# A change to a kernel

A Trainium2 kernel in Tile. Each change is traced through the code before it is run; then its result is given, and at the end why.

## The inputs

From the reference program:

~~~python
D_MODEL = 1024
BATCH = 1
SEQ = 2048
DEPTH = 1
N_MEM = 256
MLA_HEADS = 4
MLA_NOPE = 128
MLA_ROPE = 64
MLA_V = 128
Q_LORA_RANK = 384
KV_LORA_RANK = 256
Q_BLOCK = 128
ROPE_THETA = 10000.0
GDN_HEADS = 4
GDN_DK = 128
GDN_DV = 128
GDN_CONV = 4
GDN_CHUNK = 64
MEM_HEADS = 4
MEM_DH = 128
D_MIX = MLA_HEADS * MLA_V + GDN_HEADS * GDN_DV + MEM_HEADS * MEM_DH
GDN_QKV = 2 * GDN_HEADS * GDN_DK + GDN_HEADS * GDN_DV
IN_SPLITS = (Q_LORA_RANK, KV_LORA_RANK, MLA_ROPE, GDN_QKV, GDN_HEADS, GDN_HEADS, MEM_HEADS * MEM_DH, D_MIX)
D_IN = sum(IN_SPLITS)
EPS = 1e-6
kernel_name = 'hybrid_mla_gdn_memory_parallel_heads'
_drawn_inputs = setup_inputs
def setup_inputs(seed: int = 0) -> dict:
    key = jax.random.key(seed)
    ks = jax.random.split(key, 20)
    f32 = jnp.float32
    def normal(k, shape, scale):
        return jax.random.normal(k, shape, f32) * scale
    def gain(k, shape):
        return 1.0 + 0.02 * jax.random.normal(k, shape, f32)
    x = normal(ks[0], (BATCH, SEQ, D_MODEL), 1.0)
    mem = normal(ks[1], (BATCH, N_MEM, D_MODEL), 1.0)
    positions = (jax.random.randint(ks[2], (BATCH, 1), 0, 4096) + jnp.arange(SEQ)[None, :]).astype(jnp.int32)
    norm_in = gain(ks[3], (DEPTH, D_MODEL))
    w_in = normal(ks[4], (DEPTH, D_MODEL, D_IN), D_MODEL ** -0.5)
    q_a_norm = gain(ks[5], (DEPTH, Q_LORA_RANK))
    w_q_b = normal(ks[6], (DEPTH, Q_LORA_RANK, MLA_HEADS * (MLA_NOPE + MLA_ROPE)), Q_LORA_RANK ** -0.5)
    kv_a_norm = gain(ks[7], (DEPTH, KV_LORA_RANK))
    w_kv_b = normal(ks[8], (DEPTH, KV_LORA_RANK, MLA_HEADS * (MLA_NOPE + MLA_V)), KV_LORA_RANK ** -0.5)
    gdn_conv = normal(ks[9], (DEPTH, GDN_CONV, GDN_QKV), GDN_CONV ** -0.5)
    gdn_a_log = jnp.log(jax.random.uniform(ks[10], (DEPTH, GDN_HEADS), f32, minval=1.0, maxval=16.0))
    dt = jnp.exp(jax.random.uniform(ks[11], (DEPTH, GDN_HEADS), f32, minval=math.log(1e-3), maxval=math.log(1e-1)))
    gdn_dt_bias = dt + jnp.log(-jnp.expm1(-dt))
    gdn_norm = gain(ks[12], (DEPTH, GDN_DV))
    mem_norm = gain(ks[13], (DEPTH, D_MODEL))
    w_mem_kv = normal(ks[14], (DEPTH, D_MODEL, 2 * MEM_HEADS * MEM_DH), D_MODEL ** -0.5)
    w_out = normal(ks[15], (DEPTH, D_MIX, D_MODEL), D_MIX ** -0.5)
    norm_final = gain(ks[16], (D_MODEL,))
    return {'x': x, 'mem': mem, 'positions': positions, 'norm_in': norm_in, 'w_in': w_in,
            'q_a_norm': q_a_norm, 'w_q_b': w_q_b, 'kv_a_norm': kv_a_norm, 'w_kv_b': w_kv_b,
            'gdn_conv': gdn_conv, 'gdn_a_log': gdn_a_log, 'gdn_dt_bias': gdn_dt_bias,
            'gdn_norm': gdn_norm, 'mem_norm': mem_norm, 'w_mem_kv': w_mem_kv, 'w_out': w_out,
            'norm_final': norm_final}
def setup_inputs(seed=0):
    import zlib
    import numpy as np
    out = dict(_drawn_inputs(seed))
    spreads = {}
    factors = {'norm_in': 5.627,
     'q_a_norm': 8.0,
     'kv_a_norm': 8.0,
     'gdn_norm': 8.0,
     'mem_norm': 8.0,
     'norm_final': 2.86}
    for name, (base, spread) in spreads.items():
        noise = np.random.default_rng([zlib.crc32(name.encode()), seed]).standard_normal(out[name].shape)
        drawn = base * np.exp(spread * noise) if base else spread * noise
        out[name] = __import__('jax').numpy.asarray(drawn.astype(out[name].dtype))
    for name, factor in factors.items():
        out[name] = (out[name] * factor).astype(out[name].dtype)
    return out
~~~

## The kernel

This version passes the check below. Parts that the changes do not touch are left out, as marked.

~~~python
import math
from contextlib import ExitStack
import numpy as np
import concourse.bass as bass
import concourse.tile as tile
from concourse import mybir
from concourse.masks import make_identity
from concourse._compat import with_exitstack
F32 = mybir.dt.float32
F32R = mybir.dt.float32r
I32 = mybir.dt.int32
AF = mybir.ActivationFunctionType
# ... lines 13 to 16 left out
P = 128
S = 2048
D = 1024
KT = D // P
HALF = 1024
NH = 4
CK = 128
NCK = HALF // CK
# ... lines 25 to 30 left out
FIRST = 4
# ... lines 32 to 36 left out
CONV = 4
# ... lines 38 to 44 left out
def _pi_parts():
    two_pi = 2.0 * math.pi
    parts = []
    rest = two_pi
    for _ in range(3):
# ... lines 50 to 56 left out
def hybrid_layer(ctx, tc, a, out):
    nc = tc.nc
    V, A, G, PE = nc.vector, nc.scalar, nc.gpsimd, nc.tensor
    def raw(t):
        return t.bitcast(F32) if t.dtype == F32R else t
    def dma(out, in_):
        nc.sync.dma_start(out=raw(out), in_=raw(in_))
    const = ctx.enter_context(tc.tile_pool(name="const", bufs=1))
    dram = ctx.enter_context(tc.tile_pool(name="dram", bufs=1, space=DRAM))
    def dt(name, shape, dtype=F32):
# ... lines 67 to 75 stand in the diff
    tsys = [[dt(f"tsys{i}_{h}", [32, 32, 32]) for h in range(NH)] for i in range(2)]
    craw_d = {n: [[dt(f"craw{n}_{i}_{b}", [P, 512]) for b in range(4)] for i in range(n)] for n in (2, 3)}
    krr_d = [dt(f"krr{b}", [64, 512]) for b in range(4)]
    qn_d = [[dt(f"qn{h}_{b}", [2, P, 512]) for b in range(4)] for h in range(NH)]
    qr_d = [dt(f"qr{b}", [2, NH * 32, 2, 512]) for b in range(4)]
    kn_d = [[dt(f"kn{h}_{b}", [2, P, 512]) for b in range(4)] for h in range(NH)]
    kr_d = [dt(f"kr{b}", [2, 32, 2, 512]) for b in range(4)]
    v_d = [dt(f"v{b}", [2, 4, P, 512]) for b in range(4)]
    mq_d = [[dt(f"mq{h}_{b}", [2, P, 512]) for b in range(4)] for h in range(NH)]
# ... lines 85 to 88 left out
    ident = const.tile([P, P], F32, name="ident")
    make_identity(nc, ident)
    ones = const.tile([P, P], F32R, name="ones")
    eps = const.tile([P, 1], F32, name="eps")
    V.memset(eps, EPS)
    eps4 = const.tile([P, 1], F32, name="eps4")
    V.memset(eps4, 4.0 * EPS)
    halfpi = const.tile([P, 1], F32, name="halfpi")
    V.memset(halfpi, math.pi / 2)
    neg = const.tile([P, P], F32, name="neg")
# ... lines 99 to 107 stand in the diff
        deferred.append((t, a[name]))
        return t
    g_in = cload("norm_in", [P, KT])
    g_q = cload("q_a_norm", [P, 3])
    g_kv = cload("kv_a_norm", [P, 2])
    g_gdn = cload("gdn_norm", [P, 1])
    g_mem = cload("mem_norm", [P, KT])
    taps = cload("gdn_conv", [P, 12, 4])
# ... lines 116 to 153 left out
        return max(arrival(x, "PE") for x in tiles)
# ... lines 155 to 178 left out
        src = args[2] if op == "matmul" else args[1]
# ... lines 180 to 197 left out
    V, A, G, PE = (Timed(nc.vector, "DVE", dve_cost), Timed(nc.scalar, "ACT", act_cost),
                   Timed(nc.gpsimd, "POOL", pool_cost), Timed(nc.tensor, "PE", pe_cost))
    late = []
    def dma(out, in_, awaited=True):
        touch(in_, out)
        t = max(arrival(in_, "SP"), used.get(out.tensor.name, 0.0), floor.get(out.tensor.name, 0.0))
        if t > max(T["PE"], T["SP"]) + DEFER:
            late.append((t, out, in_))
            t += 1125 + free(out) * out.shape[0] * 4 / 360
            wrote(out, "SP", t + 700)
            if awaited:
                step_end[0] = max(step_end[0], t + 900)
        else:
            issue(t, out, in_, awaited)
    def issue(t, out, in_, awaited):
# ... lines 213 to 218 left out
        if awaited:
# ... lines 220 to 230 left out
        PE.matmul(ps, lh, rh, start=first, stop=False)
        PE.matmul(ps, lh, rl, start=False, stop=False)
        PE.matmul(ps, ll, rh, start=False, stop=last)
    bg = []
    POLL = 600.0
    def spawn(gen):
        bg.append([T["PE"], gen])
# ... lines 238 to 247 left out
    def idle():
        assert bg and T["PE"] < 3e6, (avail, done, bg)
        T["PE"] = max(T["PE"], min(i[0] for i in bg))
        pump()
    avail = {}
    done = {}
    def can(**need):
        return all(avail[k] >= n for k, n in need.items())
    def grab(**need):
        assert can(**need)
        for k, n in need.items():
            avail[k] -= n
    def take(**need):
        while not can(**need):
            yield POLL
        grab(**need)
    def give(**need):
        for k, n in need.items():
            avail[k] += n
    pool = ctx.enter_context(tc.tile_pool(name="sb", bufs=1))
    class Rings:
        @staticmethod
        def tile(shape, dtype, name, tag, bufs):
            n = rings.setdefault(tag, [])
            old = n[-bufs] if len(n) >= bufs else None
            flush(lambda x: old in (x[1].tensor.name, x[2].tensor.name))
            t = pool.tile(shape, dtype, name=name, tag=tag, bufs=bufs)
            floor[t.tensor.name] = used.get(old, 0.0)
            n.append(t.tensor.name)
# ... lines 277 to 283 stand in the diff
        t = pp.tile(list(shape), dtype, name=name, tag=tag, bufs=PS[tag])
        floor[t.tensor.name] = psum_free(tag)
        rings[tag].append(t.tensor.name)
        return t
# ... lines 288 to 296 stand in the diff
        return psum(name, "mm")
    def psg(name):
        return psum(name, "g")
    def inverse_rms(ss, n, tag="rc", bufs=2):
        m = ss.shape[1]
        rc = sb.tile([P, 3, 4], F32R, name="rc", tag=tag, bufs=bufs)
        r, hi, lo = raw(rc[:, 0, 0:m]), rc[:, 1, 0:m], rc[:, 2, 0:m]
        A.activation(r, ss, AF.Sqrt, bias=eps, scale=1.0 / n)
        V.reciprocal(r, r)
        V.tensor_copy(hi, r)
        V.tensor_tensor(lo, r, hi, op=ALU.subtract)
        return hi, lo
    def spread(parts):
        m = parts[0].shape[1]
        dgs = []
        for part in parts:
            dgs.append(t2("dg", (P, m, P), F32R))
            V.tensor_tensor(dgs[-1], ident.unsqueeze(1).broadcast_to([P, m, P]),
                            raw(part).unsqueeze(2).broadcast_to([P, m, P]), op=ALU.mult)
        yield 0
        rb = psg("rb")
        for i, dg in enumerate(dgs):
            PE.matmul(rb[:, :m * P], ones, dg, start=i == 0, stop=i == 1)
        return rb
    def row_of(parts):
        rb = yield from spread(parts)
        width = parts[0].shape[1] * P
        r = t2("rstd", (P, width))
        A.copy(r, rb[:, :width])
        yield 0
        return r
    def rstd_of(acc, n):
        m = acc.shape[1] // P
        ps = psg("sq")
        for c in range(m):
            PE.transpose(ps[:, c * P:(c + 1) * P], acc[:, c * P:(c + 1) * P], ident)
        ss = sb.tile([P, 4], F32, name="xss", tag="xss", bufs=2)
        V.tensor_reduce(ss[:, 0:m], ps.rearrange("p (c t) -> p c t", t=P)[:, 0:m, :], axis=AX.X, op=ALU.add)
        parts = inverse_rms(ss[:, 0:m], n)
        yield 0
        return (yield from row_of(parts))
    def token_sums(rows, n):
        ss = sb.tile([P, 4], F32, name="xss", tag="xss", bufs=2)
        for j in range(n):
            A.activation(rows[j], rows[j], AF.Square, accum_out=ss[:, j:j + 1])
            if j % 2:
                yield 0
        return ss[:, 0:n]
    def sumsq(xs, width=512):
# ... lines 346 to 352 left out
    def trig_tables():
        parts = _pi_parts()
        magic = 1.5 * 2.0**23
        for b in range(2):
            bs = slice(b * HALF, (b + 1) * HALF)
# ... lines 358 to 379 left out
            dma(out=trig[0, :, bs], in_=ang)
            yield 0
            give(page=3)
        done["trig"] = True
    def evac_split(ps, dst, n=512):
        hi = t2("ehi", (P, n), F32R)
        lo = t2("elo", (P, n), F32R)
        A.copy(hi, ps)
        V.tensor_tensor(lo, ps, hi, op=ALU.subtract)
# ... lines 389 to 408 stand in the diff
            ss = sb.tile([P, 4], F32, name="xss", tag="xss", bufs=2)
            for j in range(4):
                yield from take(page=1)
                row = page("xrow")
                dma(out=row, in_=a["x"][(b * 4 + j) * P:(b * 4 + j + 1) * P, :])
                yield 0
                A.activation(row, row, AF.Square, accum_out=ss[:, j:j + 1])
                give(page=1)
# ... lines 417 to 430 stand in the diff
        w = sb.tile([P, 512], F32, name="wr", tag="wr", bufs=2)
        dma(out=w, in_=a["w_in"][m, :, kh * 512:(kh + 1) * 512])
        return w
    def w_split(w):
        wh = sb.tile([P, 512], F32R, name="wh", tag="wh", bufs=3)
        copy(wh, w)
        wl = sb.tile([P, 512], F32R, name="wl", tag="wl", bufs=3)
        lesser("wl").tensor_tensor(wl, w, wh, op=ALU.subtract)
        return wh, wl
    def copy(out, in_):
        if max(T["ACT"], T["PE"]) <= max(T["DVE"], T["PE"]) + CBIAS:
            A.copy(out, in_)
        else:
            V.tensor_copy(out, in_)
# ... lines 445 to 457 left out
        ps = {}
        for kh in range(2):
            yield (job, kh, blocks, ps)
    def run_unit(unit, w):
        job, kh, blocks, ps = unit
        wh, wl = w
        for b in blocks:
            if kh == 0:
                ps[b] = psm("ip")
            hh, hl, _ = H[b]
# ... lines 468 to 476 left out
    def stream(src):
        loaded, split = [], []
        src = iter(src)
# ... lines 480 to 497 left out
        while True:
# ... lines 499 to 508 left out
            u, w = split.pop(0)
# ... lines 510 to 513 left out
            run_unit(u, w)
    inv = [sb.tile([P, 8, P], F32, name=f"inv{i}", tag="page", bufs=16) for i in range(2)]
    for t in inv:
        nc.gpsimd.memset(t, 0.0)
# ... lines 518 to 524 stand in the diff
    def key_rope(hf, b):
        c0 = hf * HALF + b * 512
        while "trig" not in done:
            yield POLL
        yield from take(t2=3)
        kr, cs, sn = t2("kr"), t2("cs"), t2("sn")
        dma(out=kr[0:64], in_=krr_d[hf * 2 + b])
        dma(out=cs, in_=trig[0, :, c0:c0 + 512])
        dma(out=sn, in_=trig[1, :, c0:c0 + 512])
# ... lines 534 to 541 left out
        hi = cs.bitcast(F32R)
        A.copy(hi[0:64], tA[0:64])
        lo = sn.bitcast(F32R)
# ... lines 545 to 548 left out
        give(t2=3)
        done[("kr", hf * 2 + b)] = True
    def token_scalars(hf, res):
        yield from take(page=1)
# ... lines 553 to 555 left out
        at, bt, z, z2, pl, gc = (tk(i) for i in range(6))
        dma(out=at, in_=ab[hf, 0:4].rearrange("h (c t) -> (h c) t", t=P))
        dma(out=bt, in_=ab[hf, 4:8].rearrange("h (c t) -> (h c) t", t=P))
# ... lines 559 to 561 left out
        V.tensor_scalar(bt, bt, 1.0, None, op0=ALU.add)
        V.reciprocal(bt, bt)
        V.tensor_scalar(at, at, dtb, None, op0=ALU.add)
        V.tensor_scalar(z, at, -1.0, None, op0=ALU.mult)
        V.tensor_tensor(z, z, at, op=ALU.min)
        A.activation(z, z, AF.Exp)
        V.tensor_scalar(z2, z, 2.0, None, op0=ALU.add)
        V.reciprocal(z2, z2)
        V.tensor_tensor(z, z, z2, op=ALU.mult)
        V.tensor_tensor(z2, z, z, op=ALU.mult)
# ... lines 572 to 575 left out
        V.scalar_tensor_tensor(pl, pl, 1.0, z, op0=ALU.add, op1=ALU.mult)
        V.tensor_scalar(at, at, 0.0, None, op0=ALU.max)
        V.scalar_tensor_tensor(at, pl, 2.0, at, op0=ALU.mult, op1=ALU.add)
# ... lines 579 to 581 left out
        V.tensor_scalar(at, at, ea, None, op0=ALU.mult)
        V.memset(pl, 0.0)
        V.tensor_tensor_scan(gc, at, pl, 0.0, op0=ALU.add, op1=ALU.add)
        yield 0
        eg, rem, ce, hb = z, z2, pl, at
        A.activation(eg, gc, AF.Exp)
# ... lines 588 to 604 stand in the diff
        def rest(b, raw, yb):
            for j in range(3):
                V.scalar_tensor_tensor(yb, raw[:, j:j + 512], taps[:, i, j:j + 1], yb,
                                       op0=ALU.mult, op1=ALU.add)
                if j % 2:
                    yield 0
            th = raw[:, 0:512]
            A.activation(th, yb, AF.Tanh, scale=0.5)
            yield 0
            V.scalar_tensor_tensor(yb, th, 1.0, yb, op0=ALU.add, op1=ALU.mult)
            give(x2=1)
            if i >= 8:
                dma(out=gv_d[i - 8][hf * 2 + b], in_=yb)
                if b == 1:
                    give(page=1)
            yield 0
            done[("conv", hf, i, b)] = True
        def consume(b, ps):
# ... lines 623 to 638 stand in the diff
                yield POLL
            ps = psg("sq")
            for c in range(4):
                cs = slice(c * P, (c + 1) * P)
                PE.transpose(ps[:, cs], src[:, b * 512 + c * P:b * 512 + (c + 1) * P], ident)
            for c in range(4):
                cs = slice(c * P, (c + 1) * P)
                A.activation(ps[:, cs], ps[:, cs], AF.Square, accum_out=sums[:, i * 4 + c:i * 4 + c + 1])
            yield 0
# ... lines 648 to 662 stand in the diff
            t = x2(name)
# ... lines 664 to 695 stand in the diff
                ps = psg("kk")
                for c in range(2):
                    cc = c2 * 2 + c
                    PE.matmul(ps[:, c * 256:(c + 1) * 256], k[:, b * 512 + cc * P:b * 512 + (cc + 1) * P],
                              kq[:, cc, :, :], start=True, stop=True)
                o = b * 4 + c2 * 2
                ps4 = ps.rearrange("p (c i t) -> p c i t", c=2, i=2)
                dec = gr3[:, c2 * 2:c2 * 2 + 2, :]
# ... lines 704 to 706 left out
                dma(out=at_d[hf][h][:, o * P:(o + 2) * P], in_=atm.rearrange("p c t -> p (c t)"), awaited=False)
                if b == 0 and c2 == 1:
                    gr = decay_row(1)
                yield 0
        give(A=1)
        done["rows"] = done.get("rows", 0) + 1
        for bk in range(4):
            bs = slice(bk * 32, bk * 32 + 32)
            dma(out=lsys[hf][h].rearrange("(c b) (j i) -> b j c i", b=4, j=32)[bk], in_=LT[bs, :, bs])
        yield from take(lt=1)
# ... lines 717 to 719 left out
        dma(out=X, in_=a["eye4"])
# ... lines 721 to 734 left out
        yield from take(TT=1)
        yield 0
        give(lt=1)
        done["solves"] = done.get("solves", 0) + 1
        TT = inv[h % 2]
        for bk in range(4):
            bs = slice(bk * 32, bk * 32 + 32)
            dma(out=TT[bs, :, bs], in_=tsys[hf][h].rearrange("(c b) j i -> b j c i", b=4)[bk])
        yield from take(t2=1)
        yield 0
        for n in (32, 64):
# ... lines 746 to 751 left out
            for o, lo, hi in pairs:
                for i in range(n // 32):
                    for j in range(i, n // 32):
                        src, dst = slice(o + i * 32, o + i * 32 + 32), slice(o + j * 32, o + j * 32 + 32)
# ... lines 756 to 776 left out
        give(t2=1, LT=1)
        while not all(done.get(("conv", hf, 8 + h, b)) for b in range(2)):
            yield POLL
        yield from take(scan=1, P2=1)
        oT = q
        def v_load(c):
            v = t2("gv")
            dma(out=v, in_=gv_d[h][hf * 2 + c // 4])
            aT = sb.tile([P, 4, P], F32, name="aT", tag="m2", bufs=9)
            dma(out=aT.rearrange("p c t -> p (c t)"), in_=at_d[hf][h][:, c * P:c * P + 512])
            return v, aT
        yield from take(t2=1)
# ... lines 789 to 802 stand in the diff
                aT = nxt_a
                if c == 0:
                    v, nxt_a = v_load(4)
                else:
# ... lines 807 to 819 stand in the diff
            PE.matmul(pa[:, 128:256], TT[:, c, :], r, start=True, stop=True)
            A.copy(vn, pa[:, 128:256])
            yield 0
            PE.matmul(pa[:, 256:384], kt[:, c % 4, :], vn, start=True, stop=True)
            V.scalar_tensor_tensor(s1, s0, el[:, cl:cl + 1], pa[:, 256:384], op0=ALU.mult, op1=ALU.add)
            t = step_end[0]
            PE.matmul(po, q[:, tsl], s0, start=True, stop=False)
            PE.matmul(po, aT[:, c % 4, :], vn, start=False, stop=True)
            A.copy(oT[:, tsl], po)
# ... lines 829 to 835 stand in the diff
            for c in range(4):
                A.activation(sq[:, c * P:(c + 1) * P], oT[:, b * 512 + c * P:b * 512 + (c + 1) * P], AF.Square,
                             accum_out=ro[:, b * 4 + c:b * 4 + c + 1])
            give(t2=1)
            yield 0
        A.activation(ro, ro, AF.Sqrt, bias=eps, scale=1.0 / P)
        V.reciprocal(ro, ro)
# ... lines 843 to 861 left out
        give(page=1)
        done[("gdn", hf)] = done.get(("gdn", hf), 0) + 1
    def small_weights(srcs):
        def load(src):
            w = sb.tile([P, src.shape[1]], F32, name="bw", tag="m2", bufs=9)
            dma(out=w, in_=src, awaited=False)
            return w
        def split(w):
            n = w.shape[1]
            wh = sb.tile([P, n], F32R, name="bwh", tag="m2", bufs=9)
            copy(wh, w)
            wl = sb.tile([P, n], F32R, name="bwl", tag="m2", bufs=9)
            lesser("bwl").tensor_tensor(wl, w, wh, op=ALU.subtract)
            return wh, wl
        w = load(srcs[0])
        yield 2800
        cur = split(w)
        w = load(srcs[1])
        yield 0
        for i in range(len(srcs)):
# ... lines 882 to 887 left out
            cur = nxt
    def low_rank(hf, n, gain, srcs, use):
        yield from take(page=2 * n)
        hs, ls = ([[], []] for _ in range(2))
# ... lines 892 to 911 left out
        yield from take(bw=1)
# ... lines 913 to 920 left out
        give(bw=1)
        for b in range(2):
            done[("rank", n, hf * 2 + b)] = True
        give(page=2 * n)
    def q_use():
# ... lines 926 to 932 left out
        def use(hf, t, hs, ls, wh, wl):
# ... lines 934 to 943 left out
            for b in range(2):
# ... lines 945 to 959 left out
                for i, (o, hi) in enumerate(((tA, cs.bitcast(F32R)), (tC, sn.bitcast(F32R)))):
# ... lines 961 to 963 left out
                    for part, t_ in enumerate((hi, lo)):
                        dma(out=qr_d[hf * 2 + b][part, :, i, :], in_=t_, awaited=False)
# ... lines 966 to 968 left out
    def kv_use():
        def use(hf, t, hs, ls, wh, wl):
            for b in range(2):
# ... lines 972 to 980 left out
                for c2 in range(2):
# ... lines 982 to 993 left out
                    for i, t_ in enumerate((hi, lo)):
                        dma(out=v_d[hf * 2 + b][i, c2 * 2:c2 * 2 + 2, :, n0:n0 + 256].rearrange("c p n -> p c n"),
                            in_=t_, awaited=False)
                    yield 0
        return use
    def mem_proj():
        yield from take(page=4, bw=1)
        rows = [page("mrow") for _ in range(2)]
# ... lines 1002 to 1004 left out
        ss = yield from token_sums(rows, 2)
        parts = inverse_rms(ss, D)
        yield from take(t2=3)
# ... lines 1008 to 1028 left out
        give(t2=3)
# ... lines 1030 to 1032 left out
        ps = None
        for w in small_weights(srcs):
# ... lines 1035 to 1037 left out
            wh, wl = w
# ... lines 1039 to 1048 left out
            else:
                c, kq = divmod(i - 8, 4)
# ... lines 1051 to 1065 left out
        give(bw=1, page=4)
        done["mem"] = True
    def m2(name, shape=(P, 512), dtype=F32):
        return sb.tile(list(shape), dtype, name=name, tag="m2", bufs=9)
    def two_k(name, dtype=F32R):
        while True:
# ... lines 1072 to 1078 stand in the diff
        while not all(done.get(e) for e in events):
            yield POLL
    kv = {}
    kr, kr_tags = {}, []
    qs_ = {}
    mem = {}
    cm = []
    def causal_mask():
        t, _ = yield from two_k("cmask", F32)
# ... lines 1088 to 1091 left out
    def kv_loader():
        for h in range(NH):
            for c in range(4):
                yield from until(("rank", 2, c), ("kr", c))
                yield from take(kv=4)
                for i in range(2):
                    t, k = yield from two_k("kn")
                    dma(out=t, in_=kn_d[h][c][i], awaited=False)
                    kv[h, c, i] = t, k
                if h == 0:
                    for part in range(2):
                        t, k = yield from two_k("kr")
                        src = kr_d[c][part].rearrange("r i t -> (r i) t")
                        dma(out=t[0:64], in_=src, awaited=False)
                        if part == 0:
                            dma(out=t[64:128], in_=src, awaited=False)
                        kr[c, part] = t
                        kr_tags.append(k)
                for i in range(2):
                    t, k = yield from two_k("vn")
                    t4 = t.rearrange("p (c d) -> p c d", d=P)
                    dma(out=t4, in_=v_d[c][i, :, :, h * P:(h + 1) * P].rearrange("c p d -> p c d"), awaited=False)
                    kv[h, c, 2 + i] = t4, k
    def mem_loader():
        while done.get("rows", 0) < 8 or "mem" not in done or ("rank", 3, 3) not in done:
            yield POLL
        yield from take(page=4)
        for i in range(2):
            t = page("mkp").bitcast(F32R).rearrange("p (h m) -> p h m", h=NH)
            dma(out=t, in_=mk_d[i].rearrange("p (h m) -> p h m", h=NH), awaited=False)
            u = page("mvp").bitcast(F32R).rearrange("p (b d) -> p b d", b=2)
            dma(out=u, in_=mv_d[i].rearrange("b p d -> p b d"), awaited=False)
            mem[i] = t, u
    def q_load(kind, h, gq):
        yield from take(q=1)
# ... lines 1127 to 1131 left out
        src = (qn_d if kind == "mla" else mq_d)[h][b]
        dma(out=t, in_=src[:, :, o:o + 256].rearrange("i p t -> p i t"), awaited=False)
        ks = [k]
        r = None
        if kind == "mla":
            r, k = yield from two_k("qr")
            for part in range(2):
                dma(out=r[part * 64:(part + 1) * 64, 0:256],
                    in_=qr_d[b][part, h * 32:(h + 1) * 32, :, o:o + 256].rearrange("r i t -> (r i) t"),
                    awaited=False)
# ... lines 1142 to 1144 left out
        give(q=1)
# ... lines 1146 to 1148 left out
        return sb.tile([P, n], F32, name=name, tag=name, bufs=bufs)
    scale = (128 + 64) ** -0.5
# ... lines 1151 to 1176 left out
    def apply_values(prob, nkb, vh, vl, diag, t, c0):
        yield from take(**{"av" + str(int(diag)): 1, "P2": 1})
        gt = sb.tile([P, 512], F32, name="gt", tag="wr", bufs=2)[:, 0:256]
        dma(out=gt, in_=gate_d[t][c0 // 512][:, c0 % 512:c0 % 512 + 256], awaited=False)
# ... lines 1181 to 1190 left out
            th = sb.tile([P, 2, 256], F32R, name="th", tag="wh", bufs=3)
# ... lines 1192 to 1204 left out
        cur = [transposes(0)]
# ... lines 1206 to 1226 left out
        dma(out=mix_d[c0 // 512][o:o + 2, :, t, :].rearrange("c p t -> p c t"),
            in_=gt.rearrange("p (c t) -> p c t", t=P), awaited=False)
# ... lines 1229 to 1311 left out
        V.tensor_reduce(m, ps, axis=AX.X, op=ALU.max)
# ... lines 1313 to 1324 left out
        hs = slice(h * P, (h + 1) * P)
# ... lines 1326 to 1338 left out
    def mem_scores(h, gq):
        while ("mem", h, gq) not in qs_ or 1 not in mem:
            yield None
        qn, _, ks = qs_.pop(("mem", h, gq))
        while not can(mj=1):
            yield None
        grab(mj=1)
# ... lines 1346 to 1348 left out
        ps = psum("sc", "mm").rearrange("p (r m) -> p r m", r=2)
# ... lines 1350 to 1370 left out
    def attention(order):
        for kind, h, gq in order:
# ... lines 1373 to 1378 left out
            if (kind, h, gq) == ("mla", NH - 1, ORDER[-1][-1]):
# ... lines 1380 to 1382 left out
                spawn(out_mixes())
    def start_attention():
        give(q=4, kv=20, mj=2, av0=1, av1=1)
        spawn(causal_mask())
        spawn(q_loader(attention_order()))
        spawn(kv_loader())
# ... lines 1389 to 1402 stand in the diff
        while done.get(("gdn", 1), 0) < NH:
            yield POLL
    wo = {}
    reserve = [0]
    mixes = {}
    def out_weights():
        for n in range(2):
            for t in range(12):
                while True:
                    if avail["page"] > reserve[0]:
                        grab(page=1)
                        pg = page("wop").bitcast(F32R)
                        hi, lo = pg[:, 0:512], pg[:, 512:1024]
                        break
                    if sum(avail[k] for k in ("h", "m2", "v2")) > 3:
                        hi, _ = yield from two_k("woh")
                        lo, _ = yield from two_k("wol")
# ... lines 1420 to 1430 left out
    def out_mixes():
        for i, tb in enumerate(out_order()):
# ... lines 1433 to 1444 left out
            parts = []
            for j in range(3):
                hi, hk = yield from two_k("mh")
                lo, lk = yield from two_k("ml")
                hi, lo = (v.rearrange("p (t c) -> p t c", c=P) for v in (hi, lo))
# ... lines 1450 to 1466 left out
        A.activation(rs, rs, AF.Sqrt, bias=eps, scale=1.0 / D)
# ... lines 1468 to 1472 left out
        dma(out=out[tb * P:(tb + 1) * P, :], in_=xo[:, 1])
        yield 0
        give(hb=1)
    gf = []
    def out_proj():
        while not can(page=1):
            yield None
        grab(page=1)
        gf.append(page("gf"))
        reserve[0] = 0
        dma(out=gf[0], in_=a["norm_final"].partition_broadcast(P), awaited=False)
        group = 2
        order = out_order()
        for tb0 in range(0, S // P, group):
            tbs = order[tb0:tb0 + group]
            for sub in ([tbs] if tb0 == 0 else [[tb] for tb in tbs]):
                ss = {tb: small("ss", 2, 4) for tb in sub}
                for n in range(2):
# ... lines 1491 to 1493 left out
                    for t in range(12):
# ... lines 1495 to 1497 left out
                        for tb in sub:
                            hi, lo = mixes[tb][0][t // 4][:2]
# ... lines 1500 to 1512 left out
    def head_jobs(hf, h, res):
        q, k, v = [], [], []
        return [Job(T_GDN + h, conv_consume(hf, h, q), dict(page=2, x2=2)),
                Job(T_GDN + 4 + h, conv_consume(hf, 4 + h, k), dict(x2=2),
                    after=lambda: spawn(delta_head(hf, h, q[0], k[0], res))),
                Job(T_GDN + 8 + h, conv_consume(hf, 8 + h, v), dict(x2=2, page=1))]
    def rank_jobs(hf, t0, n, gain, srcs, use):
        js = []
# ... lines 1521 to 1544 stand in the diff
        return Job(T_GATE + t, consume, after=after)
    q_srcs = [a["w_q_b"][t] for t in range(6)]
    kv_srcs = [a["w_kb"][t] for t in range(4)] + [a["w_vb"][t] for t in range(2)]
    def jobs_of(hf):
# ... lines 1549 to 1551 left out
        js = [[Job(T_MISC, misc_consume(hf), after=lambda: (spawn(token_scalars(hf, res)), spawn(ropes(hf))))]]
# ... lines 1553 to 1575 left out
                return j
        return None
    def x_second(xs):
        while len(inv_rms) < 2:
# ... lines 1580 to 1652 stand in the diff
                mm3(ps[i], ws[i][0][:, ks], ws[i][1][:, ks], hh[k], hl[k], k == 0, k == KT - 1)
# ... lines 1654 to 1680 stand in the diff
        js, first = x_opening()
        picked = 0
        spawn(later_rows())
        for hf in range(2):
            if hf:
                js = jobs_of(hf)
                first = []
            while len(first) < SECOND:
# ... lines 1689 to 1700 left out
            while len(js) > last:
                if hf == 0 and not asked and not any("x2" in s[0].need for s in js):
                    asked = True
                    xs = []
# ... lines 1705 to 1716 left out
            if hf == 0:
                if not asked:
                    xs = []
# ... lines 1720 to 1757 left out
    cq, ckv, kr, gdn, ga, gb, mq, gate = np.split(w, np.cumsum([384, 256, 64, 1536, 4, 4, 512])[:], axis=1)
# ... lines 1759 to 1775 left out
        "w_in": _tiles(np.concatenate([misc, gdn, cq, ckv, mq, gate], axis=1)),
# ... lines 1777 to 1809 left out
~~~

## The check

Each version is built for the chip and then run in the instruction-level simulator with its race detector on. The run must end, and the outputs must be finite and agree with the reference within bounds. A version can fail by a data race, a semaphore race, a deadlock, NaN or inf, wrong values, a read of memory that it has not written, or a refusal by the build. The simulator fills memory that was never written with NaN and refuses most reads of bytes that still belong to an earlier tile. Tile gives a tile its slot at its first write; tiles of one tag take their slots in the order in which the code first writes them, while other ready work may be reordered; a deadlock over slots is found when the kernel is built.

## Change 1, to the kernel above

~~~diff
--- before.py
+++ after.py
@@ -67,9 +67,9 @@
         return dram.tile(list(shape), dtype, name=name, tag=name)
     trig = dt("trig", [2, P, S])
     ab = dt("ab", [2, 8, HALF])
-    rows_g = dt("rows_g", [2, 3, 32 * P])
+    rows_g = dt("rows_g", [2, 32 * P])
     rows_l = dt("rows_l", [2, 32])
-    rows_n = dt("rows_n", [2, NH, 16 * P])
+    rows_n = dt("rows_n", [2, NH, 24 * P])
     at_d = [[dt(f"at{i}_{h}", [P, 8 * P]) for h in range(NH)] for i in range(2)]
     gv_d = [[dt(f"gv{h}_{b}", [P, 512]) for b in range(4)] for h in range(NH)]
     lsys = [[dt(f"lsys{i}_{h}", [32, 32 * 32]) for h in range(NH)] for i in range(2)]
@@ -99,9 +99,6 @@
     V.memset(neg, 0.0)
     G.affine_select(out=neg, in_=neg, compare_op=ALU.is_ge, fill=-1e30, base=0,
                     pattern=[[1, P]], channel_multiplier=-1)
-    nrm = const.tile([16, 1], F32, name="nrm")
-    V.memset(nrm, 1.0)
-    V.memset(nrm[0:8], CK ** -0.5)
     deferred = []
     def cload(name, shape):
         t = const.tile(list(shape), F32, name=name)
@@ -277,7 +274,7 @@
             return t
     sb = Rings
     pp = ctx.enter_context(tc.tile_pool(name="ps", bufs=1, space=PSUM))
-    one = sb.tile([P, P], F32, name="one", tag="x2", bufs=15)
+    one = sb.tile([P, P], F32, name="one", tag="x2", bufs=13)
     nc.vector.memset(one, 1.0)
     nc.vector.tensor_copy(ones, one)
     def psum(name, tag, shape=(P, 512), dtype=F32):
@@ -288,9 +285,9 @@
     avail.update({"page": 10, "x2": CONV, "t2": 4, "lt": 1, "scan": 1, "A": 1, "N": 1, "P2": 2, "bw": 1, "LT": 2, "TT": 2,
                   "h": 0, "hb": 0, "v2": 0, "m2": 0, "q": 0, "kv": 0, "mj": 0, "av0": 0, "av1": 0})
     def x2(name, shape=(P, 512), dtype=F32):
-        return sb.tile(list(shape), dtype, name=name, tag="x2", bufs=15)
+        return sb.tile(list(shape), dtype, name=name, tag="x2", bufs=13)
     def t2(name, shape=(P, 512), dtype=F32):
-        return sb.tile(list(shape), dtype, name=name, tag="x2", bufs=15)
+        return sb.tile(list(shape), dtype, name=name, tag="x2", bufs=13)
     def page(name):
         return sb.tile([P, HALF], F32, name=name, tag="page", bufs=16)
     def psm(name):
@@ -389,20 +386,14 @@
         dma(out=dst(0), in_=hi, awaited=False)
         dma(out=dst(1), in_=lo, awaited=False)
     def x_rows(b):
-        rows = []
-        for j in range(2):
-            t = sb.tile([P, 2, D], F32, name="xrow", tag="hb", bufs=4)
-            for i in range(2):
-                tb = b * 4 + j * 2 + i
-                dma(out=t[:, i], in_=a["x"][tb * P:(tb + 1) * P, :])
-                rows.append(t[:, i])
+        rows = [page("xrow") for _ in range(4)]
+        for j in range(4):
+            dma(out=rows[j], in_=a["x"][(b * 4 + j) * P:(b * 4 + j + 1) * P, :])
         return rows
     def x_load(b, k):
         x = x2("x")
         dma(out=x, in_=a["xT"][k * P:(k + 1) * P, b * 512:(b + 1) * 512])
         return x
-    def x_scale(x, k, r):
-        V.scalar_tensor_tensor(x, x, g_in[:, k:k + 1], r, op0=ALU.mult, op1=ALU.mult)
     inv_rms = {}
     def later_rows():
         for b in (2, 3):
@@ -417,14 +408,26 @@
             inv_rms[b] = inverse_rms(ss, D, f"xr{b}", 1)
             yield 0
     H = [None, None]
+    R = [None, None]
+    def rms_row(b, parts):
+        R[b] = None
+        rb = yield from spread(parts)
+        r = sb.tile([P, 512], F32, name="rms", tag="rms", bufs=2)
+        A.copy(r, rb)
+        R[b] = r
+    def scaled(out, ps, b):
+        while R[b] is None:
+            idle()
+        V.tensor_tensor(out, ps, R[b][0:out.shape[0]], op=ALU.mult)
     def x_split(b, k, x):
         hh, hl, big = H[b]
         hi = sb.tile([P, 512], F32R, name="hh", tag="h", bufs=16)
-        A.copy(hi, x)
+        g = g_in[:, k:k + 1]
+        A.activation(hi, x, AF.Copy, scale=g)
         if k % 4 == 0:
             big.append(sb.tile([P, S], F32R, name="hl", tag="hb", bufs=4))
         lo = big[-1][:, (k % 4) * 512:(k % 4 + 1) * 512]
-        (G if k % 3 == 2 else V).tensor_tensor(lo, x, hi, op=ALU.subtract)
+        V.scalar_tensor_tensor(lo, x, g, hi, op0=ALU.mult, op1=ALU.subtract)
         hh.append(hi)
         hl.append(lo)
     def w_load(m, kh):
@@ -518,7 +521,7 @@
     def misc_consume(hf):
         def consume(b, ps):
             abt = t2("abt")
-            A.copy(abt[0:72], ps[0:72, :])
+            scaled(abt[0:72], ps[0:72, :], b)
             dma(out=ab[hf, :, b * 512:(b + 1) * 512], in_=abt[64:72])
             dma(out=krr_d[hf * 2 + b], in_=abt[0:64])
         return consume
@@ -588,17 +591,16 @@
         A.activation(rem, gc, AF.Exp, bias=gc[:, P - 1:P], scale=-1.0)
         V.scalar_tensor_tensor(ce, eg, -1.0, bt, op0=ALU.mult, op1=ALU.mult)
         V.tensor_scalar(hb, bt, 0.5, None, op0=ALU.mult)
-        for i, t in enumerate((gc, bt, eg)):
-            dma(out=rows_g[hf, i].rearrange("(r t) -> r t", t=P), in_=t)
+        dma(out=rows_g[hf].rearrange("(r t) -> r t", t=P), in_=gc)
         dma(out=rows_l[hf].rearrange("(r t) -> r t", t=1), in_=eg[:, P - 1:P])
-        cols = sb.tile([P, 4, 32], F32, name="cols", tag="cols", bufs=2)
+        cols = sb.tile([P, 5, 32], F32, name="cols", tag="cols", bufs=2)
         el = sb.tile([P, 32], F32, name="el", tag="el", bufs=2)
         dma(out=el, in_=rows_l[hf].partition_broadcast(P))
         yield 0
         pc = psg("pc")
-        for i, t in enumerate((gc, hb, ce, rem)):
+        for i, t in enumerate((gc, hb, ce, rem, eg)):
             PE.transpose(pc[:, i * 32:(i + 1) * 32], t, ident[0:32, 0:32])
-        V.tensor_copy(cols, pc[:, 0:128].rearrange("p (i r) -> p i r", r=32))
+        V.tensor_copy(cols, pc[:, 0:160].rearrange("p (i r) -> p i r", r=32))
         res["cols"], res["el"] = cols, el
         give(page=1)
     def conv_consume(hf, i, y, key=None):
@@ -623,16 +625,16 @@
             if not y:
                 y.append(page("y"))
             raw = x2("raw", (P, 515))
-            A.copy(raw[:, 3:515], ps)
+            scaled(raw[:, 3:515], ps, b)
             V.tensor_copy(raw[:, 0:3], hist[:, i, :])
             V.tensor_copy(hist[:, i, :], raw[:, 512:515])
             yb = y[0][:, b * 512:(b + 1) * 512]
-            A.activation(yb, ps, AF.Copy, scale=taps[:, i, 3:4])
+            A.activation(yb, raw[:, 3:515], AF.Copy, scale=taps[:, i, 3:4])
             spawn(rest(b, raw, yb))
         return consume
     def delta_head(hf, h, q, k, res):
         yield from take(N=1)
-        sums = sb.tile([P, 16], F32, name="sums", tag="sums", bufs=2)
+        sums = sb.tile([P, 16], F32, name="sums", tag="sums", bufs=4)
         for i in range(4):
             src, b = (q, k)[i // 2], i % 2
             while not done.get(("conv", hf, (h, 4 + h)[i // 2], b)):
@@ -648,15 +650,23 @@
         A.activation(sums, sums, AF.Sqrt, bias=eps4)
         V.reciprocal(sums, sums)
         yield 0
-        ps = psg("rn")
-        PE.transpose(ps[0:16, 0:P], sums, ident)
-        rn = sb.tile([16, P], F32, name="rn", tag="rn", bufs=2)
-        V.tensor_scalar(rn, ps[0:16, 0:P], nrm, None, op0=ALU.mult)
-        dma(out=rows_n[hf, h].rearrange("(r t) -> r t", t=P), in_=rn)
-        give(N=1)
         while "cols" not in res:
             yield POLL
         cols, el = res["cols"], res["el"]
+        hs = slice(h * 8, (h + 1) * 8)
+        nk = sums[:, 8:16]
+        fac = sb.tile([P, 24], F32, name="fac", tag="fac", bufs=2)
+        V.tensor_scalar(fac[:, 0:8], sums[:, 0:8], CK ** -0.5, None, op0=ALU.mult)
+        V.scalar_tensor_tensor(fac[:, 8:16], nk, 2.0, cols[:, 1, hs], op0=ALU.mult, op1=ALU.mult)
+        V.tensor_tensor(fac[:, 16:24], fac[:, 0:8], cols[:, 4, hs], op=ALU.mult)
+        kfac = sb.tile([P, 2, 8], F32, name="kfac", tag="kfac", bufs=4)
+        V.tensor_tensor(kfac, cols[:, 2:4, hs], nk.unsqueeze(1).broadcast_to([P, 2, 8]), op=ALU.mult)
+        ps = psg("rn")
+        PE.transpose(ps[0:24, 0:P], fac, ident)
+        rn = sb.tile([24, P], F32, name="rn", tag="rn", bufs=1)
+        V.tensor_copy(rn, ps[0:24, 0:P])
+        dma(out=rows_n[hf, h].rearrange("(r t) -> r t", t=P), in_=rn)
+        give(N=1)
         yield from take(A=1, LT=1)
         LT = sb.tile([P, 8, P], F32, name="LT", tag="page", bufs=16)
         def row(name, src):
@@ -664,32 +674,27 @@
             dma(out=t, in_=src.partition_broadcast(P))
             return t
         def rows(b):
-            hb = slice(h * HALF + b * 512, h * HALF + (b + 1) * 512)
-            return (row("nk", rows_n[hf, h, HALF + b * 512:HALF + (b + 1) * 512]),
-                    row("br", rows_g[hf, 1, hb]), row("nq", rows_n[hf, h, b * 512:(b + 1) * 512]),
-                    row("er", rows_g[hf, 2, hb]))
+            return [row("fr", rows_n[hf, h, i * HALF + b * 512:i * HALF + (b + 1) * 512]) for i in range(3)]
         def decay_row(b):
-            return row("gr", rows_g[hf, 0, h * HALF + b * 512:h * HALF + (b + 1) * 512])
+            return row("gr", rows_g[hf, h * HALF + b * 512:h * HALF + (b + 1) * 512])
         gr, cur = decay_row(0), rows(0)
         kq = page("kq").rearrange("p (c i t) -> p c i t", c=4, i=2)
         yield 0
         for b in range(2):
             bs = slice(b * 512, (b + 1) * 512)
-            nk, br, nq, er = cur
+            nq, nb, ne = (t.rearrange("p (c t) -> p c t", t=P) for t in cur)
             gc = cols[:, 0, h * 8 + b * 4:h * 8 + b * 4 + 4]
             gr3 = gr.rearrange("p (c t) -> p c t", t=P)
             V.tensor_tensor(gr3, gr3, gc.unsqueeze(2).broadcast_to([P, 4, P]), op=ALU.subtract)
             V.tensor_tensor(gr3, gr3, neg.unsqueeze(1).broadcast_to([P, 4, P]), op=ALU.add)
             A.activation(gr, gr, AF.Exp)
-            V.tensor_tensor(k[:, bs], k[:, bs], nk, op=ALU.mult)
-            yield 0
-            V.tensor_tensor(kq[:, :, 0, :], k[:, bs].rearrange("p (c t) -> p c t", t=P),
-                            br.rearrange("p (c t) -> p c t", t=P), op=ALU.mult)
-            V.tensor_tensor(kq[:, :, 1, :], q[:, bs].rearrange("p (c t) -> p c t", t=P),
-                            nq.rearrange("p (c t) -> p c t", t=P), op=ALU.mult)
-            yield 0
-            V.tensor_tensor(q[:, bs].rearrange("p (c t) -> p c t", t=P), kq[:, :, 1, :],
-                            er.rearrange("p (c t) -> p c t", t=P), op=ALU.mult)
+            k3, q3 = (t[:, bs].rearrange("p (c t) -> p c t", t=P) for t in (k, q))
+            V.tensor_tensor(kq[:, :, 0, :], k3, nb, op=ALU.mult)
+            yield 0
+            V.tensor_tensor(kq[:, :, 1, :], q3, nq, op=ALU.mult)
+            V.tensor_tensor(q3, q3, ne, op=ALU.mult)
+            V.tensor_tensor(gr3, gr3, nk[:, b * 4:b * 4 + 4].unsqueeze(2).broadcast_to([P, 4, P]), op=ALU.mult)
+            yield 0
             if b == 0:
                 cur = rows(1)
             for c2 in range(2):
@@ -789,14 +794,14 @@
         v, nxt_a = v_load(0)
         yield 0
         for c in range(NCK):
+            cl = h * 8 + c
             if c % 4 == 0:
                 kt = sb.tile([P, 4, P], F32, name="kt", tag="m2", bufs=9)
                 vt = sb.tile([P, 4, P], F32, name="vt", tag="m2", bufs=9)
-                for src, o, dst, ci in ((v, 0, vt, 1), (k, c, kt, 3)):
+                for src, o, dst, col in ((v, 0, vt, cols[:, 1, cl:cl + 4]), (k, c, kt, kfac[:, 1, c:c + 4])):
                     ps = psg("tr")
                     for cc in range(4):
                         PE.transpose(ps[:, cc * P:(cc + 1) * P], src[:, (o + cc) * P:(o + cc + 1) * P], ident)
-                    col = cols[:, ci, h * 8 + c:h * 8 + c + 4]
                     V.tensor_tensor(dst, ps.rearrange("p (c t) -> p c t", t=P),
                                     col.unsqueeze(2).broadcast_to([P, 4, P]), op=ALU.mult)
                     yield 0
@@ -807,13 +812,12 @@
                     give(t2=1)
             g = hf * NCK + c
             s0, s1 = st[h][g % 2], st[h][(g + 1) % 2]
-            cl = h * 8 + c
             tsl = slice(c * P, (c + 1) * P)
             pa = psum("pa", "scan")
             po = pa[:, 384:512]
             PE.matmul(pa[:, 0:P], k[:, tsl], s0, start=True, stop=True)
-            r = sb.tile([P, P], F32, name="r", tag="r", bufs=2)
-            V.scalar_tensor_tensor(r, pa[:, 0:P], cols[:, 2, cl:cl + 1], vt[:, c % 4, :],
+            r = sb.tile([P, P], F32, name="r", tag="r", bufs=1)
+            V.scalar_tensor_tensor(r, pa[:, 0:P], kfac[:, 0, c:c + 1], vt[:, c % 4, :],
                                    op0=ALU.mult, op1=ALU.add)
             yield 0
             vn = sb.tile([P, P], F32, name="vn", tag="vn", bufs=2)
@@ -829,7 +833,7 @@
             step_end[0] = t
             yield 0
         give(scan=1, P2=1, TT=1, page=1)
-        ro = sb.tile([P, 16], F32, name="ro", tag="sums", bufs=2)[:, 0:NCK]
+        ro = sb.tile([P, NCK], F32, name="ro", tag="ro", bufs=2)
         for b in range(2):
             yield from take(t2=1)
             sq = t2("sq")
@@ -1072,7 +1076,7 @@
             for tag, k in (("h", "h"), ("m2", "m2"), ("x2", "v2")):
                 if avail[k] > 0:
                     avail[k] -= 1
-                    bufs = {"h": 16, "m2": 9, "x2": 15}[tag]
+                    bufs = {"h": 16, "m2": 9, "x2": 13}[tag]
                     return sb.tile([P, 512], dtype, name=name, tag=tag, bufs=bufs), k
             yield POLL
     def until(*events):
@@ -1389,14 +1393,14 @@
         spawn(mem_loader())
         spawn(hand_over())
     def hand_over():
-        yield from until(("rank", 3, 3))
+        yield from until(("rank", 3, 3), ("rank", 2, 3), "mem")
         give(m2=5)
         while done.get("rows", 0) < 8:
             yield POLL
         yield from take(A=1, x2=CONV)
         give(v2=8)
         yield from until_gdn()
-        give(v2=3, m2=4, page=6)
+        give(v2=1, m2=4, page=6)
         yield from take(t2=4)
         give(v2=4)
     def until_gdn():
@@ -1521,24 +1525,30 @@
         for i in range(n):
             def consume(b, ps, i=i):
                 t = t2("craw")
-                A.copy(t, ps)
+                scaled(t, ps, b)
                 dma(out=craw_d[n][i][hf * 2 + b], in_=t)
             js.append(Job(t0 + i, consume))
         js[-1].after = lambda: spawn(low_rank(hf, n, gain, srcs, use))
         return js
     def mem_q(hf, h):
         def consume(b, ps):
-            evac_split(ps, lambda i: mq_d[h][hf * 2 + b][i])
+            t, hi = t2("mq"), t2("ehi", dtype=F32R)
+            scaled(t, ps, b)
+            A.copy(hi, t)
+            lo = t.bitcast(F32R)
+            V.tensor_tensor(lo, t, hi, op=ALU.subtract)
+            dma(out=mq_d[h][hf * 2 + b][0], in_=hi, awaited=False)
+            dma(out=mq_d[h][hf * 2 + b][1], in_=lo, awaited=False)
         return Job(T_MQ + h, consume)
     def ropes(hf):
         for b in range(2):
             yield from key_rope(hf, b)
     def gate(hf, t):
         def consume(b, ps):
-            th = t2("th")
-            A.activation(th, ps, AF.Tanh, scale=0.5)
-            gt = t2("gt")
-            V.scalar_tensor_tensor(gt, th, 1.0, ps, op0=ALU.add, op1=ALU.mult)
+            gt, th = t2("gt"), t2("th")
+            scaled(gt, ps, b)
+            A.activation(th, gt, AF.Tanh, scale=0.5)
+            V.scalar_tensor_tensor(gt, th, 1.0, gt, op0=ALU.add, op1=ALU.mult)
             dma(out=gate_d[t][hf * 2 + b], in_=gt)
         def after():
             done[("gate", hf, t)] = True
@@ -1580,73 +1590,71 @@
             yield POLL
         while done.get("rows", 0) < NH:
             yield POLL
-        yield from take(A=1, x2=CONV, t2=1)
+        yield from take(A=1, x2=CONV)
         done["room"] = True
-        r = yield from row_of(inv_rms[2])
         for k in range(KT):
             xs.append(x_load(2, k))
-        yield 0
-        for k in range(KT):
-            x_scale(xs[k], k, r)
-            yield 0
-        give(t2=1)
         done["preload"] = True
     def x_opening():
-        grab(A=1, x2=CONV, page=FIRST)
-        rows = x_rows(0)
+        grab(A=1, x2=CONV, page=FIRST + 4)
         js = jobs_of(0)
         first = [pick(js, 0) for _ in range(FIRST)]
-        wp = []
-        for j in first:
-            wp.append(page("wp"))
-            dma(out=wp[-1][:, 0:512], in_=a["w_in"][j.m, :, 0:512])
-        xs = [x_load(0, k) for k in range(KT)]
+        wp = [page("wp") for _ in first]
+        xs = []
         dma(out=g_in, in_=a["norm_in"], awaited=False)
+        for i, j in enumerate(first):
+            dma(out=wp[i][:, 0:512], in_=a["w_in"][j.m, :, 0:512])
+            if i == 0:
+                xs.append(x_load(0, 0))
+        xs += [x_load(0, k) for k in range(1, KT)]
         for j, w in zip(first, wp):
             dma(out=w[:, 512:1024], in_=a["w_in"][j.m, :, 512:1024])
-        def run(gen):
-            try:
-                while True:
-                    next(gen)
-            except StopIteration as e:
-                return e.value
-        def split(w):
-            wh, wl = (sb.tile([P, 512], F32R, name=n, tag="m2", bufs=9) for n in ("wh", "wl"))
+        rows = x_rows(0)
+        for t, src in deferred:
+            if t is not g_in:
+                dma(out=t, in_=src, awaited=False)
+        def split_first(w, *tags):
+            wh, wl = (sb.tile([P, 512], F32R, name=n, tag=t, bufs={"m2": 9}.get(t, 3))
+                      for n, t in zip(("wh", "wl"), tags))
             copy(wh, w)
             lesser("wl").tensor_tensor(wl, w, wh, op=ALU.subtract)
             return wh, wl
-        parts = inverse_rms(run(token_sums(rows, 4)), D)
-        rows = x_rows(1)
-        for t, src in deferred:
-            if t is not g_in:
-                dma(out=t, in_=src, awaited=False)
-        r = run(spread(parts))
         H[0] = [], [], []
-        ws = [split(w[:, 0:512]) for w in wp]
-        for k in range(KT):
-            x_scale(xs[k], k, r)
+        ws = []
+        for i in range(FIRST):
+            ws.append(split_first(wp[i][:, 0:512], "m2", "m2"))
+            if i == 0:
+                x_split(0, 0, xs[0])
+        for k in range(1, KT):
             x_split(0, k, xs[k])
         xs = [x_load(1, k) for k in range(KT)]
-        def block1():
+        def behind():
+            ss = yield from token_sums(rows, 4)
+            rows[:] = x_rows(1)
+            parts = inverse_rms(ss, D)
+            yield 0
+            yield from rms_row(0, parts)
+            H[1] = [], [], []
+            for k in range(KT):
+                x_split(1, k, xs[k])
+                yield 0
+            give(A=1, x2=CONV)
+            done["block1"] = True
             ss = yield from token_sums(rows, 4)
             parts = inverse_rms(ss, D)
             yield 0
-            r = yield from row_of(parts)
-            H[1] = [], [], []
-            for k in range(KT):
-                x_scale(xs[k], k, r)
-                x_split(1, k, xs[k])
-                yield 0
+            yield from rms_row(1, parts)
+            give(page=4)
             V.tensor_scalar(g_gdn, g_gdn, 0.5, None, op0=ALU.mult)
-            give(A=1, x2=CONV, page=FIRST)
-            done["block1"] = True
-        grab(t2=1)
-        spawn(block1())
+        spawn(behind())
         ps = [psm("ip") for _ in first]
         hh, hl, _ = H[0]
         for k in range(KT):
+            if k == KT // 2 - 1:
+                late_ws = [split_first(w[:, 512:1024], *(("wh", "wl") if i < 3 else ("m2", "m2")))
+                           for i, w in enumerate(wp)]
             if k == KT // 2:
-                ws = [split(w[:, 512:1024]) for w in wp]
+                ws = late_ws
             ks = slice(k % 4 * P, (k % 4 + 1) * P)
             for i in range(FIRST):
                 T["PE"] = max(T["PE"], ready(hh[k], hl[k], *ws[i]))
@@ -1654,27 +1662,25 @@
                 pump()
         for i in range(FIRST):
             first[i].consume(0, ps[i])
+        give(page=FIRST)
         while "block1" not in done:
             idle()
-        give(t2=1)
         return js, first
     def x_switch(b, xs):
-        H[b] = [], [], []
         while "preload" not in done:
             idle()
+        H[b] = [], [], []
+        spawn(rms_row(b, inv_rms[2 + b]))
         if b == 0:
             for k in range(KT):
                 x_split(0, k, xs[k])
             xs[:] = [x_load(3, k) for k in range(KT)]
             return
         def block3():
-            yield from take(t2=1)
-            r = yield from row_of(inv_rms[3])
             for k in range(KT):
-                x_scale(xs[k], k, r)
                 x_split(1, k, xs[k])
                 yield 0
-            give(t2=1, A=1, x2=CONV)
+            give(A=1, x2=CONV)
             done["block3"] = True
         spawn(block3())
     def source():
~~~

### Trace

1. The hunks in order.
- DRAM: `rows_g` shrinks to [2, 4096]; `rows_n` grows to 24*P per head.
- `nrm` is removed. Tag x2 goes from 15 to 13 buffers.
- `x_rows` uses pages; `x_scale` is removed.
- `R`, `rms_row` and `scaled` are new (tag rms, 2 buffers). `x_split` folds in `g_in`.
- Consumers (misc, conv, craw, mq, gate) multiply PSUM by `R[b]`.
- `cols` has five rows; `eg` is the fifth.
- `delta_head` adds `fac`, `kfac` (4 buffers), `rn` [24, P] (1 buffer) and `sums` (4 buffers); the row loads go from four to three.
- The scan takes `kfac`; `r` has 1 buffer; `ro` has its own tag.
- `hand_over` waits for more and gives v2 = 8+1+4.
- `x_second`, `x_opening` and `x_switch` are reworked.

2. Algebra of the input norm. The old code scaled x by g and by the per-token rstd before the product. Token is the free index of `ps`, so `V.tensor_tensor(out, ps, R[b][0:out.shape[0]])` applies the same factor afterwards. `spread` multiplies ones by a diagonal, giving rstd on every partition, width 4*128 = 512. `x_split` makes hi = round(x*g) and lo = x*g - hi, so the pair still sums to x*g. In conv, `hist` takes `raw[:, 512:515]` after scaling, and `yb` reads `raw[:, 3:515]`, so all four taps see scaled values. The product is unchanged.

3. Legality. `scaled` has one PSUM input and one SBUF input on VectorE, which the Trainium skill's PSUM page permits (at most one PSUM tensor input). Widths are 72x512, 128x512, and 512 into columns 3:515. The `lo` subtraction moved from G/V to V, with SBUF inputs. `mem_q` writes `lo` over `t` element for element at equal addresses, and the subtraction reads `t` at those same elements, so the overlap is exact, not shifted.

4. Delta factors. `sums` columns are i*4+c: q in 0:8, k in 8:16. `fac[:, 0:8]` = nq*CK^-0.5. `fac[:, 8:16]` = nk*2*cols[1], and cols[1] = 0.5*bt, so nk*bt. `fac[:, 16:24]` = scaled nq*eg. All 24 columns are written before the transpose. Row 8i+c lands at DRAM offset i*1024+c*128, and the read takes i*HALF+b*512: at i=0, b=0, 0:512; at i=1, b=0, 1024:1536; at i=2, b=1, 2560:3072, the end of 3072. In range and in the order nq, nb, ne.

5. Does the missing in-place `k*nk` leave a factor out? The product `k` (stationary) by `kq` has key s on the partition, and `gr3` is multiplied by `nk[:, b*4:b*4+4]` per partition before `dec` is used. For both i=0 and i=1 that restores nk_s. `q3` is overwritten by ne only after `kq[:, :, 1]` read it. In the scan, `pa = k.T s0` is multiplied by `kfac[:, 0]` = ce*nk, and `kt` by `kfac[:, 1]` = rem*nk. Every use printed carries its factor.

6. `cols`: five transposes of [32,128] fill pc columns 0:160, and the copy reads 0:160. `eg` is row 4, read as `cols[:, 4, hs]`. `fac` is now built after `while "cols" not in res`, so the name exists. N is held during that wait, but `token_scalars` takes only a page, not N.

7. Reuse of `sums`, `kfac`, `r`, `rn`. The fifth `sums` belongs to half 1. Half 1 inputs wait in `x_second` for rows >= NH, so the four old readers in the row loops are already traced. The fifth `kfac` may precede the end of an old scan, but that scan needs nothing from the new head's `kfac`, so its readers can run and free the slot. `r` and `rn` with one buffer are written, read once, then rewritten; that orders them without a cycle.

8. Stale `R`? `rms_row` sets `R[b] = None` only at its first step, not at `spawn`. Could a consumer of the second half read the first half's row? A job's two units pass KT steps of matmul and `pump` per block before its consume, while the generator is due at the PE time of spawn. It runs in the first pumps. Old consumers finish inside their own `run_unit` before `x_switch` replaces `H[b]`. Third and fourth rms tiles take the slots of the first and second after those readers. The exact pump lines are left out.

9. Opening. Pages: 4 `wp` + 4 rows = 8 = FIRST+4. `x_rows(1)` is called after all Squares of block 0 rows are traced. `scaled` calls `idle()` while `R[0]` is None; `behind` is in `bg` and takes no token, so it advances. x2 slots: 8 xs + 2 dg = 10 of 13.

10. m2 in the opening. First halves take 8 of 9. At k=3 `late_ws` makes three pairs in wh/wl (3 each) and a fourth pair in m2: tiles 9 and 10. The tenth needs one of the eight, whose last reader is the k=3 matmul, traced just after. Is that a cycle? Those matmuls need `hh[3]`, `hl[3]` and old `ws`, none of which waits for the tenth tile. PE proceeds, the slot frees, and k=4 uses `late_ws`.

11. x2 at 13. `x_second` holds 8 xs, tokens allow 4 t2, leaving 1. `rms_row` makes two `dg` without a t2 token and crosses a yield: 8+4+2 = 14. A gate or mq consumer also needs two. The fourteenth then waits for a t2 holder. The delta holder of `gv` frees it through transposes into PSUM with m2 destinations, needing no later x2 tile. Holders in `q_use`, `low_rank` and `mem_proj` may need further tiles; their lines are left out, so this stays the open risk of D.

12. Attention: v2 holds 8 for long, 4 t2, 1 spare, and gate needs two. `hand_over` now waits for rank 2, rank 3 and mem, so the multi-tile t2 users are gone; printed delta users take one t2 at a time and release it. The sum 8+1+4 = 13 matches the buffers.

13. Space: rms adds 4096 bytes, x2 gives back two slots of at least 2060 bytes, `r` gives back 512; `cols`, `kfac`, `fac` and `sums` add a few hundred bytes. The net change is small.

14. Weighing. Values, indices, operands and ordering close on the printed lines. The riskiest new access is the unbudgeted `dg` pair beside eight preloaded x tiles; it is relieved by independent t2 holders freeing their slots. The forecast is a pass, with a slot deadlock as the leading alternative.

Verdict before the run: it passes the check (chance of passing: 69 in 100).

### Result

The version passed the check.

## Why change 1 passed

A near version deadlocked:

~~~text
DeadlockException: Deadlock detected!
Tile vn_10958 (needed by I-10959, InstDMACopy from kernel.py::218) is waiting for a slot of tag 'h' of pool 'sb' (bufs=16); all of that tag's slots are held by hh_5117, hh_5121, hh_5124, hh_5127, hh_5130, hh_5134, hh_5137, hh_5140, hh_5385, hh_5440, hh_5472, hh_5524, hh_5554, hh_5592, hh_5630, hh_5647.
Tile bwl_10365 (needed by I-10366, InstTensorTensor from kernel.py::193) is waiting for a slot of tag 'm2' of pool 'sb' (bufs=9); all of that tag's slots are held by aT_10255, bw_10289, bwh_10363, cmask_10342, qn_10347, qn_10352, qr_10349, qr_10354, vt_10330.
[cut]
~~~

From that version to this one:

~~~diff
--- before.py
+++ after.py
@@ -1394,5 +1394,5 @@
         spawn(hand_over())
     def hand_over():
-        yield from until(("rank", 3, 3))
+        yield from until(("rank", 3, 3), ("rank", 2, 3), "mem")
         give(m2=5)
         while done.get("rows", 0) < 8:
~~~

The rule comes from the message and the code. Tag m2 has 9 slots, and a first write waits until one is free, so the token counts must keep concurrent users within 9 unless a holder can finish without the waiting tile.

The scan has no m2 token and can hold `kt`, `vt`, the current `aT` and the prefetched `aT`: 4 slots. `small_weights`, used by `low_rank` and `mem_proj` under the single `bw` token, can hold the loaded `bw`, a current `bwh`/`bwl` pair and the next pair: up to 5. Attention gets 5 from `give(m2=5)`. At their peaks the scan with either of the others comes to 9, a projection with attention comes to 10, one more than the slots, and all three come to 14.

In the near version `give(m2=5)` followed ("rank", 3, 3) alone, while another projection could still be streaming weights. Its message shows this: `cmask`, two `qn` and two `qr` are attention's 5; `aT` and `vt` are the scan's; `bw` and `bwh` are the projection's; `bwl_10365` finds no slot.

The added `("rank", 2, 3), "mem"` delays the 5 until the other two projections have ended. Scan and attention then need 4 + 5 = 9. The `vn_10958` wait on tag h, held by 16 `hh` tiles, likely follows from the same stall, though the cut message does not prove the chain.

On a chip. No chip run of this version is shown, and a pass in the simulator leaves that open.

The trace in hindsight. The forecast was right, but the trace did not close the m2 budget in `hand_over`. Step 12 credits the new wait with removing t2 users; what it demonstrably guards is the 9 slots of m2. Its "the multi-tile t2 users are gone" is also unsupported: `key_rope` does `take(t2=3)`, and the new wait names no "kr" event.

The other counts hold on recount: 8 + 4 + 2 = 14 in step 11, 8 + 1 + 4 = 13 in step 12. Step 8 rested on left-out `pump` and `run_unit` lines, step 11 on left-out holders. The pass settles, for the checked build and simulator, the doubt about x2 at 13 and the order of `R`. The trace named D only as a risk, on x2; the near version's fault was in m2.

To carry over. When a change gives pool slots to a new phase, list every user of that tag that holds no token for it, add their peaks, and check that the event awaited before the gift ends each user the sum cannot hold.
